# A change to a kernel

A Trainium2 kernel in Tile. Each change is traced through the code before it is run; then its result is given, and at the end why.

## The inputs

From the reference program:

~~~python
D_MODEL = 1024
BATCH = 1
SEQ = 128
DEPTH = 1
DEC_BATCH = 1
DEC_SEQ = 2048
PAST_LEN = 128
GRID_W = 64
MIX_WIDTH = D_MODEL
A_WIDTH = MIX_WIDTH // 2
B_WIDTH = MIX_WIDTH - A_WIDTH
HEAD_DIM = 64
A_HEADS = A_WIDTH // HEAD_DIM
DECAY_LORA = 64
ICLR_LORA = 64
IN_WIDTH = 4 * A_WIDTH + 4 * B_WIDTH
IN_SPLITS = tuple(int(s) for s in np.cumsum([A_WIDTH] * 4 + [B_WIDTH] * 3))
NORM_EPS = 1e-6
GN_EPS = 64e-5
kernel_name = "bidir_rwkv7_shortconv_hybrid_dit_step"
_drawn_inputs = setup_inputs
def setup_inputs(seed: int = 0) -> dict:
    key = jax.random.key(seed)
    ks = jax.random.split(key, 32)
    f32 = jnp.float32
    L = DEPTH
    def nrm(k, shape, s):
        return jax.random.normal(k, shape, f32) * s
    return {
        "x_prompt": nrm(ks[0], (BATCH, SEQ, D_MODEL), 1.0),
        "x_sample": nrm(ks[1], (DEC_BATCH, DEC_SEQ, D_MODEL), 1.0),
        "c": nrm(ks[2], (DEC_BATCH, D_MODEL), 1.0),
        "state_wkv": nrm(ks[3], (DEC_BATCH, DEPTH, 2, A_HEADS, HEAD_DIM, HEAD_DIM), 0.5),
        "c_ctx": nrm(ks[4], (D_MODEL,), 1.0),
        "w_ada": nrm(ks[5], (L, D_MODEL, 3 * D_MODEL), 0.5 * D_MODEL ** -0.5),
        "b_ada": nrm(ks[6], (L, 3 * D_MODEL), 0.02),
        "norm_g": 1.0 + nrm(ks[7], (L, D_MODEL), 0.02),
        "w_in": nrm(ks[8], (L, D_MODEL, IN_WIDTH), D_MODEL ** -0.5),
        "shift_mu": jax.random.uniform(ks[9], (L, 3, A_WIDTH), f32),
        "decay_w0": jax.random.uniform(ks[10], (L, 2, A_WIDTH), f32, -4.0, 1.0),
        "decay_down": nrm(ks[11], (L, 2, D_MODEL, DECAY_LORA), D_MODEL ** -0.5),
        "decay_up": nrm(ks[12], (L, 2, DECAY_LORA, A_WIDTH), 0.5 * DECAY_LORA ** -0.5),
        "iclr_bias": nrm(ks[13], (L, 2, A_WIDTH), 0.5),
        "iclr_down": nrm(ks[14], (L, 2, D_MODEL, ICLR_LORA), D_MODEL ** -0.5),
        "iclr_up": nrm(ks[15], (L, 2, ICLR_LORA, A_WIDTH), 0.5 * ICLR_LORA ** -0.5),
        "kk_scale": 0.85 + nrm(ks[16], (L, A_WIDTH), 0.05),
        "ka_scale": 1.0 + nrm(ks[17], (L, A_WIDTH), 0.05),
        "bonus_rk": nrm(ks[18], (L, A_WIDTH), 0.1),
        "gn_w": 1.0 + nrm(ks[19], (L, A_WIDTH), 0.02),
        "gn_b": nrm(ks[20], (L, A_WIDTH), 0.02),
        "conv_w": nrm(ks[21], (L, 3, B_WIDTH), 3.0 ** -0.5),
        "w_out": nrm(ks[22], (L, MIX_WIDTH, D_MODEL), MIX_WIDTH ** -0.5),
        "final_g": 1.0 + nrm(ks[23], (D_MODEL,), 0.02),
    }
def setup_inputs(seed=0):
    import zlib
    import numpy as np
    out = dict(_drawn_inputs(seed))
    spreads = {}
    factors = {'state_wkv': 8.0, 'gn_w': 8.0, 'gn_b': 8.0, 'final_g': 2.904}
    for name, (base, spread) in spreads.items():
        noise = np.random.default_rng([zlib.crc32(name.encode()), seed]).standard_normal(out[name].shape)
        drawn = base * np.exp(spread * noise) if base else spread * noise
        out[name] = __import__('jax').numpy.asarray(drawn.astype(out[name].dtype))
    for name, factor in factors.items():
        out[name] = (out[name] * factor).astype(out[name].dtype)
    return out
~~~

## The kernel

This version passes the check below. Parts that the changes do not touch are left out, as marked.

~~~python
import numpy as np
from contextlib import ExitStack
import concourse.bass as bass
from concourse import mybir
from concourse.masks import make_identity
F32 = mybir.dt.float32
F32R = mybir.dt.float32r
BF16 = mybir.dt.bfloat16
AF = mybir.ActivationFunctionType
ALU = mybir.AluOpType
PSUM = bass.MemoryType.PSUM
DRAM = bass.MemoryType.DRAM
# ... lines 13 to 22 left out
OPS = dict(al0=0, rh0=1, ka0=2, be0=3, be1=0, ka1=1, rh1=2, al1=3)
class Ctx:
    pass
class Pool:
    def __init__(self, K, name, side, bufs=1, space=None):
        kw = dict(space=space) if space else {}
# ... lines 29 to 32 left out
def phase1(K):
    nc, tc, A, S = K.nc, K.tc, K.A, K.S
    V, G, P, T = nc.vector, nc.gpsimd, nc.scalar, nc.tensor
# ... lines 36 to 47 left out
    nc.sync.dma_start(vec[:], A["vec"])
    ones = tp.tile([128, 128], F32, tag="pv", name="ones", bufs=1)
    nc.sync.dma_start(ones[:], A["cst"][:, 0:128])
# ... lines 51 to 62 left out
    def ts(o, i, s1, s2=None, o0=ALU.mult, o1=ALU.add, eng=V):
        if s2 is None:
# ... lines 65 to 79 left out
    def load_up():
        raw = ta_.tile([128, 2, 2, 512], F32, tag="x", name="upraw", bufs=1)
        for h in range(2):
            nc.sync.dma_start(raw[h * 64:h * 64 + 64], A["wup"].rearrange("n (d p) c -> p n d c", d=2))
# ... lines 84 to 91 left out
    def load_w(cb):
        w = wp.tile([128, 2, 8, 128], F32R, tag="w", name=f"w{cb}_{K.u()}", bufs=4)
# ... lines 94 to 96 left out
        raw = wp.tile([128, 8, 128], F32, tag="wr", name=f"wr{cb}_{K.u()}", bufs=2)
        nc.sync.dma_start(raw[:], A["win"][cb])
        P.copy(w[:, 0], raw[:])
# ... lines 100 to 103 left out
    def make_h(j, x):
        t0, n = BLK[j]
        xt, rt = x
# ... lines 107 to 109 left out
        for k in range(8):
            if k == 4:
                yield
            gs, sh = gsh[k // 4]
            for a, b, s in segs:
                c = slice(a, b)
                V.scalar_tensor_tensor(xt[:, k, c], xt[:, k, c], gs[:, k % 4, s:s + 1], rt[:, c], ALU.mult, ALU.mult)
                P.activation(hh[:, 0, k, c], xt[:, k, c], AF.Identity, bias=sh[:, k % 4, s:s + 1])
                V.scalar_tensor_tensor(hh[:, 1, k, c], xt[:, k, c], sh[:, k % 4, s:s + 1], hh[:, 0, k, c].bitcast(F32), ALU.add, ALU.subtract)
        yield
    def dense(w, hh, n, nm):
        ps = pmm.tile([128, 384], F32, tag="mm", name=f"mm{nm}_{K.u()}")
# ... lines 122 to 135 left out
    def load_x(j, pool=ta_, tag="x"):
        t0, n = BLK[j]
        xt = pool.tile([128, 8, 384], F32, tag=tag, name=f"x{j}")
        nc.sync.dma_start(xt[:, :, :n], A["xt"].rearrange("(k p) t -> p k t", p=128)[:, :, t0:t0 + n])
        return xt
    scp = cp.tile([128, 8, 32], F32, name="scp")
    G.memset(scp[:], 0.0)
    V.tensor_copy(scp[:, :, 0:2], sc[:])
    sel = cp.tile([128, 2], F32, name="sel")
    nc.sync.dma_start(sel[:], A["cst"][:, 512:514])
    def mod_rows(ps, wt, ks):
        for i, k in enumerate(ks):
            q = 32 * (k % 4)
            T.matmul(ps[q:q + 32, :], scp[:, k, :], wt[:, i, :], start=k < 4, stop=k >= 4)
    def parts_of(t_, n, nm, eng):
        hi = ta_.tile([128, 384], F32R, tag="hsh", name=f"hsh{nm}", bufs=1)
        lo = ta_.tile([128, 384], F32R, tag="vt", name=f"hsl{nm}", bufs=1)
        P.copy(hi[:, :n], t_[:, :n])
        eng.tensor_tensor(lo[:, :n], t_[:, :n], hi[:, :n].bitcast(F32), ALU.subtract)
        return hi, lo
    def part_sum(o, t_, n, nm, eng=G):
        hi, lo = parts_of(t_, n, nm, eng)
# ... lines 158 to 161 left out
    def norm(j, xt, eng=G):
# ... lines 163 to 165 left out
        for k in range(1, 8):
            sq = ta_.tile([128, 384], F32, tag="t", name=f"sqx{j}_{k}", bufs=2)
# ... lines 168 to 170 left out
        rt = ta_.tile([128, 384], F32, tag="kk", name=f"rt{j}", bufs=1)
        P.activation(rt[:, :n], ps[:, :n], AF.Sqrt, bias=eps[:], scale=1.0 / 1024)
        for c in range(0, n, 128):
            V.reciprocal(rt[:, c:c + 128], rt[:, c:c + 128])
        return xt, rt
# ... lines 176 to 181 left out
    def first_products(ws, ks):
        n = BLK[0][1]
        if ks[0] == 0:
            psf.extend(pmm.tile([128, 384], F32, tag="mm", name=f"mmf{i}_{K.u()}") for i in range(len(ws)))
# ... lines 186 to 188 left out
    for i, b in enumerate((0, 2, 1, 3)):
        pr = pmm.tile([128, 512], F32, tag="mm", name=f"psrow{b}")
        for k2 in range(2):
            wt = hsl[i][:, k2 * 4:k2 * 4 + 4] if i < 3 else hsl[k2 + 1][:, 8:12]
            nc.sync.dma_start(wt, A["wada"][b][:, k2 * 4:k2 * 4 + 4])
# ... lines 194 to 201 left out
        rows = tp.tile([128, 512], F32, tag="pv", name=f"modrow{b}", bufs=1)
        V.tensor_copy(rows[:], pr[:])
# ... lines 204 to 206 left out
        for cb in range(4):
            T.matmul(psm[hf][:, b // 2 * 4 + cb, :], rows[:, cb * 128:(cb + 1) * 128], sel[:], start=True, stop=True)
        if b >= 2:
            gs = cp.tile([128, 4, 2], F32, name=f"gs{hf}")
            sh = cp.tile([128, 4, 2], F32, name=f"sh{hf}")
            ad = lambda v: vec[:, v + hf * 4:v + hf * 4 + 4].unsqueeze(2).broadcast_to((128, 4, 2))
            V.tensor_tensor(sh[:], psm[hf][:, 0:4, :], ad(V_BSH), ALU.add)
            V.tensor_tensor(gs[:], psm[hf][:, 4:8, :], ad(V_BSC), ALU.add)
            V.scalar_tensor_tensor(gs[:], gs[:], 1.0, ad(V_NG), ALU.add, ALU.mult)
            gsh.append((gs, sh))
        if i == 0:
            xb[0] = norm(0, x0, V)
        if i == 1:
            h0 = make_h(0, xb[0])
            next(h0)
            xb[1] = norm(1, x1, V)
            first_products(wlora, range(4))
    next(h0)
# ... lines 225 to 229 left out
    for t_ in rawl:
        G.memset(t_[:, :, 0:1], 0.0)
        G.memset(t_[:, :, 65:66], 0.0)
    for t_ in rawc:
        G.memset(t_[:, 0:1], 0.0)
        G.memset(t_[:, 129:130], 0.0)
    NPP = 1
    pp = [[ca.tile([128, 6, 65], F32, name=f"pp{d}_{i}") for i in range(NPP)] for d in range(2)]
    for d in range(2):
        for t_ in pp[d]:
            G.memset(t_[:, :, 64 * d:64 * d + 1], 1.0)
    carry = cp.tile([128, 2, 3, 64], F32, name="vcarry")
    cnt = dict(raw=0, rawc=0, pp=0)
# ... lines 243 to 248 left out
    def shifted(ps, j, mi, g, nm, bufs=2):
# ... lines 250 to 253 left out
        P.copy(rp[:, :R, 1:65], ps[:, lo:n].rearrange("p (r c) -> p r c", c=64))
        q1 = tp.tile([128, 384], F32, tag="q1", name=f"q1{nm}_{K.u()}", bufs=2)
        P.activation(q1[:, :n], ps[:, :n], AF.Identity, scale=dcol(D_MU1 + mi * 4 + g))
        s = tp.tile([128, 384], F32, tag="sh", name=f"sh{nm}_{K.u()}", bufs=2)
        G.tensor_tensor(s[:, lo:n].rearrange("p (r c) -> p r c", c=64), rp[:, :R, 0:64], rp[:, :R, 2:66], ALU.add)
        if lo:
            rc = rot(rawc, "rawc")
            P.copy(rc[:, 1:129], ps[:, 0:128])
            V.tensor_tensor(s[:, 0:128], rc[:, 0:128], rc[:, 2:130], ALU.add)
        o = ta_.tile([128, 384], F32, tag=f"o{nm}", name=f"o{nm}_{K.u()}", bufs=bufs)
        V.scalar_tensor_tensor(o[:, :n], s[:, :n], dcol(D_MUH + mi * 4 + g), q1[:, :n], ALU.mult, ALU.add)
        return o
    def spill(name, g, j, t_, nm):
        t0, n = BLK[j]
        dst = S[f"ops{name[2]}"][OPS[name]] if name in OPS else S[name]
        nc.sync.dma_start(dst[g * 128:(g + 1) * 128, t0:t0 + n], t_[:, :n])
    def groupA(g, j, ws, hh, lw, pre):
        t0, n = BLK[j]
        nch = n // 64
        tl = lambda tag, b=1: (tp if tag == "sg" else ta_).tile([128, 384], F32, tag=tag, name=f"{tag}_{g}_{j}_{K.u()}", bufs=b)
# ... lines 274 to 278 left out
        pss = part_sum(onr, sq, n, f"s{g}_{j}")
# ... lines 280 to 288 left out
        for d in range(2):
            cs = slice(g * 128, g * 128 + 128)
            def lup(which):
                ps = pmm.tile([128, 384], F32, tag="mm", name=f"up{which}_{K.u()}")
# ... lines 293 to 331 left out
            kds.append(kd)
# ... lines 333 to 335 left out
        psb = part_sum(onr, bs, n, f"b{g}_{j}")
        vS = shifted(dense(wv, hh, n, "v"), j, 2, g, "v", 1)
        psv = pax.tile([128, 3, 128], F32, tag="ax", name=f"psv{g}_{j}")
        for i in range(n // 128):
            T.transpose(psv[:, i, :], vS[:, i * 128:(i + 1) * 128], idt[:])
        vt = ta_.tile([128, 3, 128], F32, tag="vt", name=f"vt{g}_{j}", bufs=1)
        c0 = 1 if lat_off(j) else 0
        if c0:
            P.copy(vt[:, 0], psv[:, 0])
        heads = lambda x: x[:, c0:n // 128].rearrange("p i (h c) -> p i h c", h=2)
        m = n // 128 - c0
        mn = ta_.tile([128, 3, 2], F32, tag="vmean", name=f"vmean{g}_{j}", bufs=1)
        V.tensor_reduce(mn[:, :m], heads(psv), mybir.AxisListType.X, ALU.add)
        V.scalar_tensor_tensor(heads(vt), mn[:, :m].unsqueeze(3).broadcast_to((128, m, 2, 64)), -1.0 / 64, heads(psv), ALU.mult, ALU.add)
        nc.sync.dma_start(S["vt"][t0:t0 + n, g * 128:(g + 1) * 128].rearrange("(a p) c -> p a c", p=128), vt[:, :n // 128])
        psg = dense(wg, hh, n, "g")
        tg = tl("sg", 2)
        P.activation(tg[:, :n], psg[:, :n], AF.Tanh, scale=0.5)
        sg = tg
        V.scalar_tensor_tensor(sg[:, :n], tg[:, :n], 1.0, psg[:, :n], ALU.add, ALU.mult)
        spill("sg", g, j, sg, "sg")
        q = tl("sp", 4)
        V.tensor_tensor(q[:, :n], psb[:, :n], vS[:, :n], ALU.mult)
        V.scalar_tensor_tensor(q[:, :n], q[:, :n], dcol(D_GBH + g), sg[:, :n], ALU.add, ALU.mult)
        spill("q", g, j, q, "q")
    def groupB(g, j, ws, hh):
# ... lines 362 to 364 left out
        tl = lambda tag, b=1: tp.tile([128, 384], F32, tag=tag, name=f"{tag}_{g}_{j}_{K.u()}", bufs=b)
# ... lines 366 to 369 left out
        P.copy(ct[:, :n], psc[:, :n])
# ... lines 371 to 379 left out
        else:
            pv = tp.tile([128, 8, 64], F32, tag="pv", name=f"pv{g}_{j}", bufs=1)
            V.tensor_tensor(pv[:, 2:2 + R, :], r3(ct[:, lo:n]), r3(psu[:, lo:n]), ALU.mult)
        psg = dense(wg, hh, n, "gb")
        tg = tl("sg", 2)
        P.activation(tg[:, :n], psg[:, :n], AF.Tanh, scale=0.5)
        sg = tg
        V.scalar_tensor_tensor(sg[:, :n], tg[:, :n], 1.0, psg[:, :n], ALU.add, ALU.mult)
# ... lines 388 to 394 left out
        if not vert:
# ... lines 396 to 399 left out
            V.tensor_tensor(o[:, :n], o[:, :n], sg[:, :n], ALU.mult)
# ... lines 401 to 403 left out
        bsv = tp.tile([128, 7, 64], F32, tag="bsv", name=f"bsv{g}_{j}", bufs=1)
        V.tensor_tensor(bsv[:, 1:1 + R, :], r3(sg[:, lo:n]), r3(psb[:, lo:n]), ALU.mult)
        if lo:
            V.tensor_tensor(o[:, 0:128], o[:, 0:128], sg[:, 0:128], ALU.mult)
            V.tensor_tensor(yb[:, 0:128], o[:, 0:128], psb[:, 0:128], ALU.mult)
            nc.sync.dma_start(S["mixT"][512 + g * 128:640 + g * 128, 0:128], yb[:, 0:128])
        gi = g - 2
        first = j == 0
        last = j == 5
        if first:
            V.memset(pv[:, 1, :], 0.0)
            r0 = 2
        else:
            cr = carry[:, gi]
# ... lines 418 to 422 left out
        ov = tp.tile([128, 7, 64], F32, tag="ob", name=f"ov{g}_{j}", bufs=1)
# ... lines 424 to 430 left out
        else:
            V.tensor_copy(carry[:, gi, 0:2, :], pv[:, R:R + 2, :])
            V.tensor_copy(carry[:, gi, 2, :], bsv[:, R, :])
# ... lines 434 to 436 left out
    def gate_rows():
        for b in range(2):
            pr = pmm.tile([128, 512], F32, tag="mm", name=f"psgr{b}")
            for k2 in range(4):
                wt = wp.tile([128, 2, 512], F32, tag="wr", name=f"wgate{b}{k2}", bufs=2)
                nc.sync.dma_start(wt[:], A["wada"][4 + b][:, k2 * 2:k2 * 2 + 2])
                mod_rows(pr, wt, (k2 * 2, k2 * 2 + 1))
                yield
            rows = tp.tile([128, 512], F32, tag="pv", name=f"gaterow{b}", bufs=1)
            P.copy(rows[:], pr[:])
            pg = pmm.tile([2, 512], F32, tag="mm", name=f"psgate{b}")
            T.matmul(pg[:], sel[:], rows[:], start=True, stop=True)
            gr = tp.tile([2, 512], F32, tag="pv", name=f"gate{b}", bufs=1)
            nc.sync.dma_start(gr[:], A["bgate"][:, b * 512:(b + 1) * 512].broadcast_to((2, 512)))
# ... lines 451 to 453 left out
    def run(gen):
        for _ in gen:
            pass
    def lora_down(j, wd, wi, pre):
        n = BLK[j][1]
        nm = j % 2
        lw = [ta_.tile([128, 384], F32R, tag=f"lw{i}_{nm}", name=f"lw{i}_{j}") for i in range(4)]
        for which, (w, fn) in enumerate(((wd, AF.Tanh), (wi, AF.Copy))):
            ps = pre[which] if pre else dense(w, hs[j], n, f"l{which}")
            f = ta_.tile([128, 384], F32, tag="sq", name=f"lf{which}_{j}", bufs=1)
            P.activation(f[:, :n], ps[:, :n], fn)
            for d in range(2):
                a, b = slice(d * 64, d * 64 + 64), slice(64 - d * 64, 128 - d * 64)
                t_ = lw[which * 2 + d]
                V.tensor_copy(t_[a, :n], f[a, :n])
                V.tensor_tensor(t_[b, :n], f[a, :n], t_[a, :n].bitcast(F32), ALU.subtract)
        return lw
    for t3, js in enumerate(THIRD):
# ... lines 472 to 474 left out
        for j in js:
            if j not in hs:
                if t3 == 0:
                    pre[0] = psf[2:]
                    ws = ws0 + [load_w(cb) for cb in (8, 12)]
                    nc.sync.dma_start(smask[:], A["cst"][:, 128:512])
# ... lines 481 to 484 left out
        for g in range(4):
            if t3 or g:
                ws = [load_w(cb + g) for cb in (4, 0, 8, 12)]
            for j in js:
                groupA(g, j, ws, hs[j], lws[j], pre.pop(j, None))
# ... lines 490 to 494 left out
        for g in range(4):
            ws = [load_w(cb + g) for cb in (20, 24, 28, 16)]
            for j in js:
                groupB(g, j, ws, hs[j])
                for _ in range(4 if t3 == 2 else 1):
                    next(early, None)
# ... lines 501 to 504 left out
        for _ in early:
# ... lines 506 to 508 left out
def layout(I):
# ... lines 510 to 515 left out
    win = np.ascontiguousarray(w.reshape(8, 128, 34, 128).transpose(2, 1, 0, 3))
    wup = np.stack([f("decay_up")[0].reshape(128, 512), f("iclr_up")[0].reshape(128, 512)])
    wada = np.ascontiguousarray(f("w_ada")[0].reshape(8, 128, 6, 512).transpose(2, 1, 0, 3))
    b = f("b_ada")[0]
    rows = [f("shift_mu")[0].reshape(-1), f("decay_w0")[0].reshape(-1), f("iclr_bias")[0].reshape(-1), f("kk_scale")[0],
            f("ka_scale")[0], f("bonus_rk")[0], f("gn_w")[0], f("gn_b")[0], f("conv_w")[0].reshape(-1), f("norm_g")[0],
            b[:1024], b[1024:2048], f("c")[0], f("c_ctx")]
    vec = np.ascontiguousarray(np.concatenate(rows).reshape(NV, 128).T)
    cst = np.zeros((128, 519), np.float32)
    cst[:64, :64] = 1
    cst[64:, 64:128] = 1
    for s in range(2):
        cst[s::32, 512 + s] = 1
        cst[np.arange(128) // 32 % 2 == s, 514 + s] = 1
    odd = np.arange(128) // 16 % 2
    cst[:, 516], cst[:, 517], cst[:, 518] = 1 - odd, odd, odd - 1
    cst[:, 128:512] = (np.arange(384) % 64 != 0).astype(np.float32)
    return dict(x=x, xt=xt, win=win, wup=wup, wada=wada, vec=vec, cst=cst)
SCR = {}
for _d in range(2):
    SCR[f"ops{_d}"] = (4, 512, NT)
# ... lines 537 to 546 stand in the diff
    D = nc.sync.dma_start
    MF, MG, ME = (0, 1), (0, 1), (2, 3)
    B = Ctx()
    O = Ctx()
    O.scaled = None
    def setup_first():
        O.r0 = Pool(K, "p2r0", "right")
        O.rI = Pool(K, "p2rI", "right")
        O.r1 = Pool(K, "p2r1", "right")
        O.pm = Pool(K, "p2m", "right", 2, PSUM)
        B.msk = O.r0.tile([128, 4, 128], F32, name="msk")
        B.mkg = O.r0.tile([128, 2, 128], F32, name="mkg")
        for i, j in enumerate((0, 2, 4, 5)):
            D(B.msk[:, i], A["msk"][:, j, 0:128])
        for i, j in enumerate((1, 3)):
            D(B.mkg[:, i], A["msk"][:, j, 64:192])
        B.I2 = O.r0.tile([128, 64], F32, name="I2")
        D(B.I2[:], A["i2"])
        B.idt = O.r0.tile([128, 128], F32, name="idt2")
        D(B.idt[:], A["idt"])
        B.hm = O.r0.tile([128, 2], F32, name="hm")
        D(B.hm[:], A["cst"][:, 514:516])
        B.ph = O.r0.tile([128, 3], F32, name="ph")
        D(B.ph[:], A["cst"][:, 516:519])
        B.slots = []
        for i in range(2):
            new_slot(O.r0)
        B.rr = ring(O.r1, 2, [128, 5, 8, 64], "rr", presetR)
    def new_slot(pool):
        i = len(B.slots)
        B.slots.append([tuple(pool.tile([128, 8, w], F32, tag=f"{n}{i}{d}", name=f"{n}{i}{d}", bufs=1) for n, w in (("F", 128), ("GA", 128), ("Q", 64))) for d in range(2)])
    def spare(i, name, dt):
        tags = ["F10", "GA10", "F11", "GA11", "F00", "F01", "GA00", "GA01"]
        if i >= 8:
            return O.rI.tile([128, 1024], dt, tag="ab", name=name, bufs=2)
        return O.r0.tile([128, 1024], dt, tag=tags[i], name=name, bufs=1)
    def setup_rest():
        O.l0 = Pool(K, "p2l0", "left")
        O.l1 = Pool(K, "p2l1", "left")
        O.p2 = Pool(K, "p2s", "left", 2, PSUM)
        O.pS = Pool(K, "p2S", "left", 4, PSUM)
        O.r2 = Pool(K, "p2r2", "right")
        new_slot(O.r2)
        cp = O.l0
        vec = cp.tile([128, 4], F32, name="vec2")
        D(vec[:], A["vec"][:, V_GW:V_GW + 4])
        B.gwh = cp.tile([128, 4], F32, name="gwh")
        V.tensor_scalar(B.gwh[:], vec[:], 0.5, None, ALU.mult)
        B.geps = cp.tile([128, 1], F32, name="geps")
        V.memset(B.geps[:], 64e-5)
# ... lines 597 to 604 stand in the diff
    def ring(pool, n, shape, name, init=None):
        l = [pool.tile(shape, F32, name=f"{name}{i}") for i in range(n)]
# ... lines 607 to 616 stand in the diff
            if k in ON_DVE:
                V.tensor_scalar(dst, src, -1.0, None, ALU.mult)
            else:
                P.activation(dst, src, AF.Copy, scale=-1.0)
        else:
            (V.tensor_copy if k in ON_DVE else P.copy)(dst, src)
    def zero(t_):
        G.memset(t_[:], 0.0)
    i2b = lambda n: B.I2[:].unsqueeze(1).broadcast_to((128, n, 64))
    def presetR(t_):
        V.tensor_copy(t_[:, 4], i2b(8))
    def presetS(t_):
        for hd in range(2):
            V.tensor_copy(t_[0:64, 0, hd], B.I2[0:64].unsqueeze(1).broadcast_to((64, 8, 64)))
    def tl(shape, tag, b, pool=None, dt=F32):
        return (pool or O.l0).tile(shape, dt, tag=tag, name=f"{tag}_{K.u()}", bufs=b)
    stages = []
    for p in range(4):
        for b in range(4):
            stages.append([(0, [(p, 2 + 8 * b + u) for u in range(8)], b), (1, [(p, 2 + 8 * (3 - b) + u) for u in range(8)], 3 - b)])
    stages.insert(15, [(d, [(u // 2, u % 2) for u in range(8)], None) for d in range(2)])
    def load(dst, d, k, units, part):
        a, b = part.start, part.stop
        p, c0 = units[0]
        n = len(units)
        src = S[f"ops{d}"][k]
        if p == units[-1][0]:
            D(dst[part], src[p * 128 + a:p * 128 + b, c0 * 64:(c0 + n) * 64].rearrange("p (u t) -> p u t", t=64))
        else:
            src = src[p * 128:(p + n // 2) * 128, 0:128].rearrange("(g p) t -> p g t", p=128)[part]
            for u in range(2):
                D(dst[part].rearrange("p (g u) t -> p u g t", u=2)[:, u], src[:, :, u * 64:u * 64 + 64])
    def load_v(dst, units):
        if units[0][0] == units[-1][0]:
            p, c0 = units[0]
            D(dst.rearrange("t u h v -> t u (h v)"), S["vt"][c0 * 64:(c0 + 8) * 64, p * 128:(p + 1) * 128].rearrange("(u t) c -> t u c", t=64))
        else:
            for u in range(2):
                D(dst.rearrange("t (g u) h v -> t u g (h v)", u=2)[:, u], S["vt"][u * 64:u * 64 + 64, :].rearrange("t (g c) -> t g c", g=4))
    H0, H1, FULL = slice(0, 64), slice(64, 128), slice(0, 128)
    def load_stk(t_, g, k):
        p, c0 = g.units[0]
        src = S[f"ops{g.d}"][k]
        if p == g.units[-1][0]:
            D(t_[0:64, 1].rearrange("c h u t -> c h (u t)"), src[p * 128:p * 128 + 128, c0 * 64:(c0 + 8) * 64].rearrange("(h c) t -> c h t", h=2))
            return
        for i in range(4):
            D(t_[0:64, 1, :, 2 * i:2 * i + 2].rearrange("c h u t -> c h (u t)"), src[i * 128:i * 128 + 128, c0 * 64:(c0 + 2) * 64].rearrange("(h c) t -> c h t", h=2))
    def half(g, n):
        h = n if g.d == 0 else 1 - n
        return slice(h * 4, h * 4 + 4)
    def partL(s, gis=(0, 1)):
        if s not in sts:
            sts[s] = Ctx()
            sts[s].g = []
        st = sts[s]
        for gi in gis:
            d, units, blk = stages[s][gi]
            g = Ctx()
            st.g.append(g)
            g.d, g.units, g.blk = d, units, blk
            g.rr = B.rr()
            if blk is None:
                for k in range(4):
                    load(g.rr[:, k], d, k, units, FULL)
            else:
                p, c0 = units[0]
# ... lines 684 to 695 stand in the diff
                        for e, er in enumerate((H0, H1)):
                            u = 2 * a + e
                            T.matmul(dst(h, a, er), w[hr_, u, :], x(hr_, u), start=True, stop=True)
            def banks(nm):
                return [O.pm.tile([128, 4, 128], F32, tag="m", name=f"ps{nm}{s}_{gi}_{h}") for h in range(2)]
            def transposes():
                ps = banks("Q")
                tiles(lambda h, a, er: ps[h][er, a, 0:64], rr[:, 3], lambda hr_, u: rr[hr_, 4, u, :])
                for h in range(2):
                    copy("q", g.Q[:, h * 4:h * 4 + 4], ps[h][:, :, 0:64])
            def product(dst, w, x, mask, nm, c0):
                ps = banks(nm)
                tiles(lambda h, a, er: ps[h][er, a, :].rearrange("p (a b) -> p a b", b=64), w, lambda hr_, u: x[hr_, :, u, :])
                for h in range(2):
                    if c0:
                        copy("f", dst[:, h * 4:h * 4 + 4, 0:c0], ps[h][:, :, 0:c0])
                    V.tensor_tensor(dst[:, h * 4:h * 4 + 4, c0:], ps[h][:, :, c0:], mask[:, c0:].unsqueeze(1).broadcast_to((128, 4, 128 - c0)), ALU.mult)
            def blocks():
# ... lines 714 to 724 stand in the diff
        zt = st.zt = tl([128, 16, 32], "zt", 2, O.rI)
        zf = zt[:].rearrange("p a b -> p (a b)")
        tmp = tl([128, 512], "ztmp", 1, O.rI)
        dg = tl([128, 16], "dgp", 1, O.rI)
        G.memset(zt[:], 0.0)
        G.tensor_copy(zf[:, 0:512:34], B.ph[:, 0:1].broadcast_to((128, 16)))
        G.tensor_copy(dg[:], ab[:].rearrange("p j i -> p (j i)")[:, 1:1024:66])
        G.tensor_scalar(zf[:, 1:512:34], dg[:], B.ph[:, 2:3], B.ph[:, 1:2], ALU.mult, ALU.add)
        tv = tmp[:].rearrange("p (j m) -> p j m", m=16)
        G.tensor_tensor(tv, ab[:, :, 0:32:2], dg[:].unsqueeze(1).broadcast_to((128, 32, 16)), ALU.mult)
        G.tensor_tensor(ab[:, :, 1:32:2], ab[:, :, 1:32:2], tv, ALU.subtract)
        for m in range(15):
            j, kn, n = 2 * m, m + 1, 30 - 2 * m
            tv = tmp[:, :kn * 2 * n].rearrange("p (q r i) -> p q r i", r=2, i=n)
            G.tensor_tensor(tv, ab[:, j:j + 2, j + 2:32].unsqueeze(1).broadcast_to((128, kn, 2, n)),
                            zt[:, :kn, j:j + 2].unsqueeze(3).broadcast_to((128, kn, 2, n)), ALU.mult)
# ... lines 741 to 765 stand in the diff
            tc.add_manual_dep(r.ins, O.scaled.name, mybir.DependencyInfo(mybir.DependencyClass.NoSync, mybir.DependencyReason.DATA), reason="order")
        V.transpose(zd[:], zr[:])
# ... lines 768 to 774 stand in the diff
                T.matmul(pu[r1, u, :], st.g[u // 8].GA[r0, u % 8, 96:128], zr[r0, u, :], start=True, stop=True)
        for r0, r1 in rows:
            copy("u", B.bu[r1], pu[r1])
        yield
        pw = O.p2.tile([128, 16, 32], F32, tag="s", name=f"psW{s}")
        for u in range(16):
            for r0, r1 in rows:
                T.matmul(pw[r0, u, :], B.bu[r1, u, :], zd[r1, u, :], start=True, stop=True)
        for r0, r1 in rows:
            copy("n", zb[r0, :, 32:64], pw[r0], True)
        yield
    def partB(s, st):
        for gi, g in enumerate(st.g):
            pool, tag = (O.pm, "m") if gi and s < NST - 3 else (O.p2, "s")
            px = [pool.tile([128, 4, 128], F32, tag=tag, name=f"psX{s}_{gi}_{e}") for e in range(2)]
            for a in range(4):
                for e, er in enumerate((H0, H1)):
                    for hd, hr_ in enumerate((H0, H1)):
# ... lines 793 to 799 stand in the diff
                for gi, g in enumerate(st.g):
                    us = half(g, n)
                    k = (h2 if g.d == 0 else 1 - h2) * 2
                    pe = O.p2.tile([128, 2, 2, 128], F32, tag="s", name=f"psE{s}_{gi}_{n}{h2}")
                    for i in range(2):
                        for hd in range(2):
                            for b, r in enumerate((H0, H1)):
                                T.matmul(pe[r, i, hd, :].rearrange("p (b t) -> p b t", b=2), g.lt[:, b, hd, us.start + k + i], g.rt[:, :, hd, us.start + k + i], start=True, stop=True)
                    V.tensor_tensor(g.E[n][:, k:k + 2].rearrange("p a b c -> p (a b) c"), pe[:].rearrange("p a b c -> p (a b) c"),
                                    B.msk[:, ME[g.d]].unsqueeze(1).broadcast_to((128, 4, 128)), ALU.mult)
                yield
    ynew = {}
    sts = {}
    held = {}
    pend = []
    def partS(s, st, nxt):
        sp = {}
        for i in range(8):
            for gi, g in enumerate(st.g):
                d = g.d
                ctx = g.blk is None
                u = i % 4 * 2 + i // 4 if ctx else i
                u = u if d == 0 else 7 - u
                p, c = g.units[u]
                if ctx:
                    first = c == (0 if d == 0 else 1)
                    lastc = not first
                else:
                    first = c == (2 if d == 0 else 33)
                    lastc = c == (33 if d == 0 else 2)
                sv = g.sv
                n, k = (u // 4 if d == 0 else 1 - u // 4), u % 4
# ... lines 832 to 847 stand in the diff
                    for r in (H0, H1):
# ... lines 849 to 855 stand in the diff
                            held[gi] = tl([64, 2, 64], "held", 2)
                            dst = held[gi][:]
                        else:
                            dst = nxt.g[gi].sv[0:64, 0 if d == 0 else 7]
                    else:
                        dst = sv[0:64, u + (1 if d == 0 else -1)]
                    r = V.tensor_tensor(dst, sp[gi][0:64, q], B.pc[0:64, d, 2 * p:2 * p + 2, c:c + 1].broadcast_to((64, 2, 64)), ALU.mult)
                    O.scaled = r.ins
                    if ctx and lastc:
                        D(S["nst"][:, d, 2 * p:2 * p + 2, :], so[:])
                if i % 4 == 3:
                    outputs(g.units[0][0], g.blk, m, sp[gi])
            yield
# ... lines 869 to 875 stand in the diff
        if m in there:
            V.tensor_tensor(y[r], src, y[r], ALU.add)
        else:
            copy("o", y[r], src)
        there.append(m)
        if len(there) == 4:
            ynew.pop((p, blk))
            pend.append(finish(p, blk, y))
    def finish(p, blk, y):
        t0 = NCTX + 512 * blk if blk is not None else 0
        sg = tl([128, 512], "sg", 1)
        if blk is None:
            parts = [(pp_, slice(pp_ * 128, pp_ * 128 + 128)) for pp_ in range(4)]
        else:
            parts = [(p, slice(0, 512))]
        def fetch(nm, t_):
            if blk is None:
                D(t_[:].rearrange("p (g t) -> p g t", t=128), S[nm][:, 0:128].rearrange("(g p) t -> p g t", p=128))
            else:
                D(t_[:], S[nm][p * 128:(p + 1) * 128, t0:t0 + 512])
        fetch("sg", sg)
        heads = lambda x: x.rearrange("p q (h v) -> p (q h) v", h=2)
        per_head = lambda x: x[:].unsqueeze(2).broadcast_to((128, 8, 64))
        if blk is None:
            mn = tl([128, 8], "ymn", 1)
            V.tensor_reduce(mn[:], heads(y[:]), mybir.AxisListType.X, ALU.add)
            V.scalar_tensor_tensor(heads(y[:]), per_head(mn), -1.0 / 64, heads(y[:]), ALU.mult, ALU.add)
        w = tl([128, 4, 128], "w", 1)
        P.activation(w[:], y[:], AF.Square)
# ... lines 905 to 910 stand in the diff
        V.tensor_tensor(heads(y[:]), heads(y[:]), per_head(ss), ALU.mult)
        q = tl([128, 512], "w", 1)
        fetch("q", q)
        yield
        pt = O.p2.tile([128, 512], F32, tag="s", name=f"psT{K.u()}")
        idm = B.idt[:]
        for i in range(4):
            if blk is None:
                dst = pt[:, i * 128:i * 128 + 128]
            else:
# ... lines 921 to 927 stand in the diff
        V.tensor_tensor(o[:], o[:], q[:], ALU.add)
        if blk is None:
            D(S["mixT"][0:512, 0:128].rearrange("(g p) t -> p g t", p=128), o[:].rearrange("p (g t) -> p g t", t=128))
        else:
            D(S["mixT"][p * 128:(p + 1) * 128, t0:t0 + 512], o[:])
        K.mixed[blk] = K.mixed.get(blk, 0) + 1
        yield
    K.mixed = {}
    def first(s):
        partL(s)
        yield from partM(s, sts[s])
        partI(s, sts[s])
    def early():
        setup_first()
        for s in range(2):
            yield from first(s)
# ... lines 944 to 958 stand in the diff
            if s == NST - 3:
# ... lines 960 to 966 stand in the diff
                O.r1.close()
                K.weights()
                tail = K.ahead()
            own, bb = bb, partB(s + 1, nxt) if nxt else iter(())
            gens = dict(b=own, B=bb, W=partW(s + 1, nxt) if nxt else iter(()), U=partU(s + 1, nxt) if nxt else iter(()),
                        M=partM(s + LA, sts[s + LA]) if s + LA < NST else iter(()))
            if s == NST - 1:
                run(own)
                O.l1.close()
                run(tail)
                tail = K.tail()
            if s >= NST - 2:
# ... lines 979 to 986 stand in the diff
                        next(gens[c], None)
                    elif c in "lr" and s + LA + 1 < NST:
# ... lines 989 to 994 stand in the diff
            for _ in f:
                pass
        for p in (O.pS, O.p2):
            p.close()
        K.rest(tail)
        for p in (O.l0, O.rI, O.r0):
            p.close()
    K.early, K.main, K.spare = early, main, spare
def layout2(I):
    f = lambda n: np.asarray(I[n], np.float32)
    st0 = np.ascontiguousarray(f("state_wkv")[0, 0].transpose(3, 0, 1, 2))
    r = np.arange(64)
    one = np.ones((64, 64), np.float32)
    m = np.ones((128, 6, 192), np.float32)
    row, col = r[:, None], r[None, :]
    for i, c in enumerate([col < row, col >= row, col <= row, col > row]):
        b = np.concatenate([one, c.astype(np.float32)], 1)
        m[:64, i, :128], m[64:, i, :128] = b, b
    for i in (1, 3):
        m[:, i, 128:160] = (np.arange(128) % 64 < 32)[:, None]
# ... lines 1015 to 1018 left out
    return dict(st0=st0, msk=m, i2=i2, idt=np.eye(128, dtype=np.float32))
SCR2 = dict(nst=(64, 2, 8, 64))
def phase3(K):
    nc, tc, A, S = K.nc, K.tc, K.A, K.S
    V, G, P, T = nc.vector, nc.gpsimd, nc.scalar, nc.tensor
    D = nc.sync.dma_start
    O = Ctx()
# ... lines 1026 to 1030 left out
    def load_k(k, hi, lo, eng):
        raw = O.r.tile([128, 1024], F32, tag="raw", name=f"woraw{k}", bufs=2)
        D(raw[:], A["wout"][k * 128:(k + 1) * 128, :])
        P.copy(hi[:], raw[:])
        eng.tensor_tensor(lo[:], raw[:], hi[:].bitcast(F32), ALU.subtract)
        wk[k] = (hi, lo)
    def load_m(pool, i, ks, b):
        t0 = i * 128
        a = "c" if ks is CONV else "a"
        mx = O.r.tile([128, 4, 128], F32, tag="raw", name=f"mx{a}{i}", bufs=2)
        D(mx[:], S["mixT"].rearrange("(k p) t -> p k t", p=128)[:, ks[0]:ks[0] + 4, t0:t0 + 128])
        mh = pool.tile([128, 4, 128], F32R, tag=f"mh{a}", name=f"mh{a}{i}", bufs=b)
        ml = pool.tile([128, 4, 128], F32R, tag=f"ml{a}", name=f"ml{a}{i}", bufs=b)
        P.copy(mh[:], mx[:])
        V.tensor_tensor(ml[:], mx[:], mh[:].bitcast(F32), ALU.subtract)
        return mh, ml
    def products(ps, ms, cs, ks, start, stop):
        mh, ml = ms
        for n, k in enumerate(ks):
# ... lines 1050 to 1053 left out
    HALF = [slice(0, 512), slice(512, 1024)]
    def weights():
        O.r = Pool(K, "p3r", "right")
        O.pr = Pool(K, "p3pr", "right", 2, PSUM)
        O.pu = O.pr
# ... lines 1059 to 1061 left out
    def ahead():
        for i in AHEAD:
# ... lines 1064 to 1066 left out
            for h in range(2):
                ps = O.pr.tile([128, 512], F32, tag="u", name=f"psa{i}_{h}")
                products(ps, ms, HALF[h], CONV, True, True)
                P.copy(z0[i][:, HALF[h]], ps[:])
                yield
    def tail():
        O.l = Pool(K, "p3l", "left")
        for k in ATT:
            load_k(k, *[K.spare((8, 9, 4, 5, 0, 1, 2, 3)[k * 2 + n], f"wo{a}{k}", F32R) for n, a in enumerate("hl")], G)
        gb = O.l.tile([128, 2, 1024], F32, name="gb")
        for s in range(2):
            D(gb[:, s], S["gate"][s:s + 1, :].broadcast_to((128, 1024)))
        fg = O.l.tile([128, 1024], F32, name="fg")
        D(fg[:], A["fg"].broadcast_to((128, 1024)))
        eps = O.l.tile([128, 1], F32, name="eps3")
        V.memset(eps[:], 1e-6)
        yield
        def tl(shape, tag, i, dt=F32, b=2):
            return O.l.tile(shape, dt, tag=tag, name=f"{tag}{i}", bufs=b)
        for i in TILES:
# ... lines 1087 to 1091 left out
            D(xt[:], A["x"][t0:t0 + 128, :])
# ... lines 1093 to 1097 left out
            for n, cs in enumerate(HALF):
                ps = O.pu.tile([128, 512], F32, tag="u", name=f"psu{i}_{cs.start}")
# ... lines 1100 to 1107 left out
                (V if last else G).tensor_tensor(z[:, cs], z[:, cs], xt[:, cs], ALU.add)
# ... lines 1109 to 1112 left out
            for cs in HALF if last else [slice(0, 1024)]:
                V.scalar_tensor_tensor(z[:, cs], z[:, cs], ss[:, 0:1], fg[:, cs], ALU.mult, ALU.mult)
                D(S["y"][t0:t0 + 128, cs], z[:, cs])
            yield
    def rest(gen):
        O.pl = Pool(K, "p3pl", "left", 6, PSUM)
        O.pu = O.pl
        for _ in gen:
# ... lines 1121 to 1124 left out
def layout3(I):
    f = lambda n: np.asarray(I[n], np.float32)
    return dict(wout=np.ascontiguousarray(f("w_out")[0]), bgate=np.ascontiguousarray(f("b_ada")[:, 2048:]),
                fg=np.ascontiguousarray(f("final_g")[None]))
def build(nc, tc, A, outs):
    K = Ctx()
    K.nc, K.tc, K.A = nc, tc, A
# ... lines 1132 to 1136 left out
    K.S = dict(outs)
# ... lines 1138 to 1145 left out
def kernel(**inputs):
# ... lines 1147 to 1149 left out
    L = {**layout(inputs), **layout2(inputs), **layout3(inputs)}
    nc = _bacc.Bacc("TRN2", target_bir_lowering=False, num_devices=1)
    arrays = {f"in_{k}": v for k, v in L.items()}
    A = {k: nc.dram_tensor(f"in_{k}", v.shape, F32, kind="ExternalInput").ap() for k, v in L.items()}
    outs = {"y": nc.dram_tensor("out_y", (NT, 1024), F32, kind="ExternalOutput").ap(),
            "nst": nc.dram_tensor("out_nst", (64, 2, 8, 64), F32, kind="ExternalOutput").ap()}
    with _tile.TileContext(nc, schedule_with_timeline_sim=True) as tc:
        build(nc, tc, A, outs)
    r = _run(nc, [arrays], core_ids=[0]).results[0]
    y, s = r["out_y"], r["out_nst"]
    return (y[None, :NCTX].copy(), y[None, NCTX:].copy(), np.ascontiguousarray(s.transpose(1, 2, 3, 0))[None, None])
~~~

## The check

Each version is built for the chip and then run in the instruction-level simulator with its race detector on. The run must end, and the outputs must be finite and agree with the reference within bounds. A version can fail by a data race, a semaphore race, a deadlock, NaN or inf, wrong values, a read of memory that it has not written, or a refusal by the build. The simulator fills memory that was never written with NaN and refuses most reads of bytes that still belong to an earlier tile. Tile gives a tile its slot at its first write; tiles of one tag take their slots in the order in which the code first writes them, while other ready work may be reordered; a deadlock over slots is found when the kernel is built.

## Change 1, to the kernel above

~~~diff
--- before.py
+++ after.py
@@ -537,10 +537,10 @@
     SCR[f"pc{_d}"] = (512, 34)
 SCR.update(vt=(NT, 512), sg=(512, NT), q=(512, NT), mixT=(1024, NT))
 NST = 17
-MORD = ("F", "GD", "Q")
+MORD = (("GD", 0), ("Q", 0), ("GD", 1), ("F", 0), ("Q", 1), ("F", 1))
 ON_DVE = ""
 LA = 3
-ORDER = ("bM", "bMW", "UUMW", "UMWl", "MBI", "BM", "B", "Br")
+ORDER = ("WbMUf", "WbMbMf", "fMUIlwf", "MfMr", "Bff", "Bfm", "ffZf", "Bf")
 def phase2(K):
     nc, tc, A, S = K.nc, K.tc, K.A, K.S
     V, G, P, T = nc.vector, nc.gpsimd, nc.scalar, nc.tensor
@@ -597,8 +597,9 @@
         B.pc = cp.tile([64, 2, 8, 34], F32, name="pc")
         for d in range(2):
             D(B.pc[:, d], S[f"pc{d}"].rearrange("(e c) n -> c e n", c=64))
-        B.lt = ring(O.l1, 2, [128, 2, 2, 8, 64], "stl", presetS)
-        B.rt = ring(O.l1, 2, [128, 2, 2, 8, 64], "str", presetS)
+        B.fs = ring(O.l1, 2, [128, 2, 2, 8, 64], "stf", presetS)
+        B.gs = ring(O.l1, 2, [128, 2, 2, 8, 64], "stg", presetS)
+        B.gs2 = ring(O.r2, 2, [128, 2, 2, 8, 64], "sth", presetS)
         B.bu = O.l1.tile([128, 16, 32], F32, name="bu")
         B.zb = O.l1.tile([128, 16, 64], F32, name="zb")
         zero(B.zb)
@@ -607,10 +608,10 @@
         if init:
             for t_ in l:
                 init(t_)
-        st = [0]
         def get():
-            st[0] += 1
-            return l[(st[0] - 1) % n]
+            l.append(l.pop(0))
+            return l[-1]
+        get.tiles = l
         return get
     def copy(k, dst, src, negate=False):
         if negate:
@@ -684,12 +685,12 @@
                 src = S[f"ops{d}"][:, p * 128:(p + 1) * 128, c0 * 64:(c0 + 8) * 64]
                 D(g.rr[:, 0:4].rearrange("p k u t -> p k (u t)"), src.rearrange("k p t -> p k t"))
     def partM(s, st):
-        st.dg = tl([128, 16, 32], "dg", 2, O.rI)
+        st.dg = tl([128, 16, 32], "dg", 1, O.rI)
         for gi, g in enumerate(st.g):
-            d = g.d
-            rr = g.rr
             g.F, g.GA, q = B.slots[s % LA][gi]
             g.Q = q[:]
+        def pieces(gi, g):
+            d, rr = g.d, g.rr
             def tiles(dst, w, x):
                 for a in range(4):
                     for h, hr_ in enumerate((H0, H1)):
@@ -714,11 +715,12 @@
                 V.scalar_tensor_tensor(st.dg[:, gi * 8:gi * 8 + 8], g.GA[:, :, 96:128], B.hm[:, 1:2], g.GA[:, :, 64:96], ALU.mult, ALU.add)
             F = lambda: product(g.F, rr[:, 0], rr[:, 4:1:-2], B.msk[:, MF[d]], "F", 64)
             GA = lambda: product(g.GA, rr[:, 3], rr[:, 1::-1], B.mkg[:, MG[d]], "G", 0)
-            ops = dict(Q=transposes, F=F, G=GA, D=blocks)
-            for piece in MORD:
-                for c in piece:
-                    ops[c]()
-                yield
+            return dict(Q=transposes, F=F, G=GA, D=blocks)
+        ops = [pieces(gi, g) for gi, g in enumerate(st.g)]
+        for piece, gi in MORD:
+            for c in piece:
+                ops[gi][c]()
+            yield
     def partI(s, st):
         ab = tl([128, 32, 32], "ab", 2, O.rI)
         V.transpose(ab[:].rearrange("p j i -> p i j"), st.dg[:].rearrange("p u i -> p i u").unsqueeze(2).broadcast_to((128, 32, 2, 16)))
@@ -741,25 +743,40 @@
             for r in range(2):
                 G.tensor_tensor(zt[:, :kn, j + 2:32], zt[:, :kn, j + 2:32], tv[:, :, r], ALU.subtract)
     def partW(s, st):
+        stack = lambda t_, b, e: t_[64:128, b].rearrange("p h u t -> p (h u) t")[:, e::2]
         for g in st.g:
-            g.lt, g.rt = B.lt(), B.rt()
-            g.fs, g.gs = (g.lt, g.rt) if g.d == 0 else (g.rt, g.lt)
-            g.E = [tl([128, 4, 2, 128], "E", 4) for _ in range(2)]
-            load_stk(g.fs, g, 2)
+            g.fs, g.gs = B.fs(), (B.gs2 if s % 2 and s < NST - 3 else B.gs)()
+            g.lt, g.rt = (g.fs, g.gs) if g.d == 0 else (g.gs, g.fs)
             load_stk(g.gs, g, 1)
-            g.sv = tl([128, 8, 2, 64], "sv", 4)
-            load_v(g.sv[64:128], g.units)
-        yield
-        stack = lambda t_, b, e: t_[64:128, b].rearrange("p h u t -> p (h u) t")[:, e::2]
         for g in st.g:
             for e, er in enumerate((H0, H1)):
                 copy("g", stack(g.gs, 1, e), g.GA[er, :, 0:64])
                 copy("h", stack(g.gs, 0, e), g.Q[er])
             yield
-    def partU(s, st):
-        rows = [(slice(sl * 64, sl * 64 + 32), slice(sl * 64 + 32, sl * 64 + 64)) for sl in range(2)]
-        zr = tl([128, 16, 32], "zr", 1, O.l1)
-        zd = tl([128, 16, 32], "zd", 1, O.l1)
+    def partw(s, st):
+        for g in st.g:
+            load_stk(g.fs, g, 2)
+            g.E = [tl([128, 4, 2, 128], "E", 4) for _ in range(2)]
+            g.sv = tl([128, 8, 2, 64], "sv", 4)
+            load_v(g.sv[64:128], g.units)
+            d, (p, c) = g.d, g.units[0 if g.d == 0 else 7]
+            if g.blk is None or c != (2 if d == 0 else 33):
+                continue
+            x = g.sv[0:64, 0 if d == 0 else 7]
+            D(x, A["st0"][:, d, 2 * p:2 * p + 2, :])
+            g.init = x
+    def partm(s, st):
+        for g in st.g:
+            x = getattr(g, "init", None)
+            if x is not None:
+                mn = tl([64, 2], "mn", 2)
+                V.tensor_reduce(mn[:], x, mybir.AxisListType.X, ALU.add)
+                V.tensor_scalar(mn[:], mn[:], -1.0 / 64, None, ALU.mult)
+                V.tensor_tensor(x, x, mn[:].unsqueeze(2).broadcast_to((64, 2, 64)), ALU.add)
+    rows = [(slice(sl * 64, sl * 64 + 32), slice(sl * 64 + 32, sl * 64 + 64)) for sl in range(2)]
+    def partZ(s, st):
+        zr = st.zr = tl([128, 16, 32], "zr", 1, O.l1)
+        zd = st.zd = tl([128, 16, 32], "zd", 1, O.l1)
         zb = B.zb
         r = V.transpose(zr[:].rearrange("p u (q h) -> p q h u", h=2), st.zt[:].rearrange("p q i -> p (q i)"))
         if O.scaled is not None:
@@ -768,7 +785,8 @@
         for r0, r1 in rows:
             copy("z", zb[r0, :, 0:32], zd[r0])
             copy("z", zb[r1, :, 32:64], zd[r1])
-        yield
+    def partU(s, st):
+        zr, zd, zb = st.zr, st.zd, B.zb
         pu = O.p2.tile([128, 16, 32], F32, tag="s", name=f"psU{s}")
         for u in range(16):
             for r0, r1 in rows:
@@ -793,7 +811,7 @@
                         T.matmul(px[e][hr_, a, :], B.zb[er, gi * 8 + hd * 4 + a, :], g.F[er, hd * 4 + a, :], start=True, stop=True)
             for e in range(2):
                 for hd, hr_ in enumerate((H0, H1)):
-                    copy("x" if hd else "y", g.fs[64:128, :, hd, e::2], px[e][hr_].rearrange("p a (b t) -> p b a t", b=2), True)
+                    copy("x", g.fs[64:128, :, hd, e::2], px[e][hr_].rearrange("p a (b t) -> p b a t", b=2), True)
             yield
         for n in range(2):
             for h2 in range(2):
@@ -832,16 +850,8 @@
                 m, q = (u % 2, u // 2) if ctx else (u // 4, u % 4)
                 if i == 0 and not ctx and gi in held:
                     G.tensor_copy(sv[0:64, u], held.pop(gi)[:])
-                if first:
-                    if ctx:
-                        G.memset(sv[0:64, u], 0.0)
-                    else:
-                        x = sv[0:64, u]
-                        D(x, A["st0"][:, d, 2 * p:2 * p + 2, :])
-                        mn = tl([64, 2], "mn", 2)
-                        V.tensor_reduce(mn[:], x, mybir.AxisListType.X, ALU.add)
-                        V.tensor_scalar(mn[:], mn[:], -1.0 / 64, None, ALU.mult)
-                        V.tensor_tensor(x, x, mn[:].unsqueeze(2).broadcast_to((64, 2, 64)), ALU.add)
+                if first and ctx:
+                    G.memset(sv[0:64, u], 0.0)
                 if i % 4 == 0:
                     sp[gi] = O.pS.tile([128, 4, 2, 64], F32, tag="S", name=f"psS{s}_{gi}_{i}")
                 for hd in range(2):
@@ -849,7 +859,7 @@
                         T.matmul(sp[gi][r, q, hd, :], g.E[n][:, k, hd, r], sv[:, u, hd, :], start=True, stop=True)
                 if not (lastc and not ctx):
                     if ctx and lastc:
-                        so = tl([64, 2, 64], "so", 2)
+                        so = tl([64, 2, 64], "so", 1)
                         dst = so[:]
                     elif (not ctx) and i == 7:
                         if nxt.g[gi].blk is None:
@@ -869,7 +879,7 @@
     def outputs(p, blk, m, ps):
         y, there = ynew.setdefault((p, blk), (None, []))
         if y is None:
-            y = tl([128, 4, 128], "y", 5)
+            y = tl([128, 4, 128], "y", 4)
             ynew[p, blk] = y, there
         r = slice(m * 64, m * 64 + 64)
         src = ps[64:128].rearrange("p q h v -> p q (h v)")
@@ -905,6 +915,7 @@
         yield
         ss = tl([128, 8], "yss", 2)
         V.tensor_reduce(ss[:], heads(w[:]), mybir.AxisListType.X, ALU.add)
+        yield
         P.activation(ss[:], ss[:], AF.Sqrt, bias=B.geps[:], scale=1.0 / 64)
         yield
         V.reciprocal(ss[:], ss[:])
@@ -921,7 +932,7 @@
                 dst = pt[:].rearrange("p (m q t) -> p m q t", m=2, q=4)[:, :, i]
             for r in (H0, H1):
                 T.matmul(dst[r], y[:, i, r], idm if blk is None else idm.rearrange("p (m t) -> p m t", m=2), start=True, stop=True)
-        o = tl([128, 512], "yo", 1)
+        o = sg
         for g_, cs in parts:
             V.scalar_tensor_tensor(o[:, cs], pt[:, cs], B.gwh[:, g_:g_ + 1], sg[:, cs], ALU.mult, ALU.mult)
         yield
@@ -944,15 +955,19 @@
     def main():
         setup_rest()
         run = lambda gen: [None for _ in gen]
+        partZ(0, sts[0])
         run(partW(0, sts[0]))
+        partw(0, sts[0])
+        partm(0, sts[0])
         run(first(2))
         partL(LA)
         run(partU(0, sts[0]))
         bb = partB(0, sts[0])
-        for _ in range(4):
+        for _ in range(3):
             next(bb)
+        partZ(1, sts[1])
         tail = iter(())
-        order = tc.manual_schedule(engines={mybir.EngineType.PE})
+        order = tc.manual_schedule(engines={mybir.EngineType.PE, mybir.EngineType.DVE, mybir.EngineType.Activation})
         for s in range(NST):
             if s == 0:
                 order.__enter__()
@@ -960,7 +975,7 @@
                 order.__exit__(None, None, None)
             st = sts.pop(s)
             nxt = sts.get(s + 1)
-            todo = [pend.pop(0) for _ in range(len(pend) if s > NST - 4 else min(1, len(pend)))]
+            todo = [pend.pop(0) for _ in range(len(pend))]
             if s == NST - 3:
                 O.pm.close()
                 O.r2.close()
@@ -979,8 +994,6 @@
                 for f in todo:
                     run(f)
             for i, _ in enumerate(partS(s, st, nxt)):
-                for f in todo[:1] if s < NST - 3 else todo:
-                    next(f, None)
                 next(tail, None)
                 for c in ORDER[i]:
                     if c in gens:
@@ -989,6 +1002,15 @@
                         partL(s + LA + 1, ("lr".index(c),))
                     elif c == "I" and s + LA < NST:
                         partI(s + LA, sts[s + LA])
+                    elif c == "w" and nxt:
+                        partw(s + 1, nxt)
+                    elif c == "m" and nxt:
+                        partm(s + 1, nxt)
+                    elif c == "Z" and s + 2 < NST:
+                        partZ(s + 2, sts[s + 2])
+                    elif c == "f":
+                        while todo and next(todo[0], 1):
+                            todo.pop(0)
             for f in todo:
                 run(f)
         for f in pend:
~~~

### Trace

1. The hunks, in the diff's order.
 - `MORD` becomes (piece, group) pairs, and `ORDER` is rewritten with new letters f, w, m, Z.
 - The `lt`/`rt` rings become `fs`, `gs` (pool l1) and `gs2` (pool r2), two tiles each, 8 KiB per partition per tile.
 - `ring` rotates its list and exposes `get.tiles`.
 - `dg` goes from 2 buffers to 1; `partM` interleaves the two groups.
 - `partW` keeps the gs load and the copies; the fs load, E, sv and the v load go to `partw`, with the first-state DMA. `partm` centres that state.
 - `partZ` is split from `partU`; the "y" copy key becomes "x".
 - `partS` loses its state load; `so` 2→1, `y` 5→4; `finish` gains a yield and sets `o = sg`.
 - `main`: new preamble, three partB steps instead of four, manual order on PE, DVE and Activation, `todo` takes all of `pend`, new letter handlers.

2. `partM`: is dg of one buffer, or the rr ring, overrun? M letters per stage: one at i=0, two at i=1, one at i=2, two at i=3, six for six pieces. By `I` at i=2 the pieces GD0, Q0, GD1, F0 have run, so both halves of dg are written before `partI` transposes them. The next dg is written in the next stage, after that read. `l` at i=2 reloads group 0's rr after F0, its last reader; `r` at i=3 comes after F1. The M, I, l, r order closes this.

3. `partZ`/`partU`/`zb`. `Z` at i=6 makes zr, zd and zb for s+2. Stage s+1 reads zb in the X products of partB, which are B letters at i=4 and i=5, before Z. `partU(s+1)` steps at i=0 and i=2, using zd from the previous stage's Z. The preamble runs partZ(0), partU(0), three partB steps (X0, X1, first E), then partZ(1). Each zb reader precedes the next writer in the trace, so one zb buffer is enough.

4. The first state. `c != (2 if d == 0 else 33)` with `units[0]` or `units[7]`: for b=0, d=0 gives c=2; d=1 has 3-b=3, c=2+24+7=33. The DMA goes to sv slot 0 or 7, where `partS` starts at i=0 (u=0 or 7). `partm` at i=5 centres it one stage ahead; the preamble does so for stage 0. The context stage takes `continue` and keeps its memset. At other stages, `nxt.g[gi].sv` is written at i=7, after `w` at i=2 created it, except across the context stage, where `held` carries the state into stage 16. Every state slot has a writer.

5. `y` with four buffers. At b=0 there are two new y, at b=1 two more: four live. At b=2 blocks 2 and 1 complete, and their finishes run within stage b=3. At the next b=0 two pending plus two new make four; those two finish by the end of that stage. At s=15 the finishes run before `partS` (`if s >= NST - 2`), leaving two, and the context adds one. Four hold.

6. `finish`. `next(todo[0], 1)` gives None on a yield and 1 at the end, so the loop advances one step and moves to the next finish only when one is exhausted. `o = sg` is an elementwise in-place operation on the same slice, then q is added and stored. The next sg tile waits for that store. Only one finish is open at a time.

7. The fs ring. Both groups take one tile each per stage, so the same two tiles serve every stage. `w` at i=2 loads fs of s+1; stage s last reads fs in its own partB, letters `b`: one at i=0 and two at i=1. All three remaining E steps (six steps minus three B letters at i=4, 5, 7) are traced before i=2. Closed.

8. The gs ring: is gs of s+1 written before stage s has finished reading its gs? `ORDER[0]` is "WbMUf", with W before b, so the write does come first, and only a different tile protects it. The choice is `(B.gs2 if s % 2 and s < NST - 3 else B.gs)()`, NST-3 = 14.
 - Stage 0: gs; stage 1: gs2; stage 2: gs. Neighbours differ.
 - Stage 13: odd and below 14, gs2. Stage 14: gs.
 - Stage 15: odd, but 15 < 14 is false, so gs. Stage 16: gs.
Stages 14, 15 and 16 share the two gs tiles. Each call rotates a list of two, so group 0 gets the same tile at 14 and at 15, and group 1 likewise.

9. The trip at s=14. `own` is partB(14), of which three steps were traced at s=13 (B at i=4, 5, 7: X0, X1, n0h0). Remaining: n0h1, n1h0, n1h1. At i=0 the first `next` of partW(15) runs `load_stk(g.gs, g, 1)` for both groups into `t_[0:64, 1]`, and copies group 0's GA and Q into partitions 64 to 127 of its gs. Only then does `b` trace n0h1: `T.matmul(pe..., g.lt[:, b, hd, ...], g.rt[:, :, hd, ...])`, where gs is `rt` for d=0 and `lt` for d=1. It reads stage 15's context operands together with stage 14's fs.
At i=1, W precedes b again, so group 1's copies also land before n1h0 and n1h1.

10. Does any line avoid this? The `s == NST - 3` branch closes pm, r2 and r1, calls weights and sets tail; it does not drain `own`. `run(own)` is only under `s == NST - 1`. `get.tiles` has no user in the printed phase 2. Ending the manual order at this point does not help: the trace itself puts the write before the read, so dependencies tracked from it give the reads stage 15's bytes, in order and without a race. All the bytes are written and finite, from the preset, DMA and copies.

11. Same at s=15: partW(16) overwrites gs before the remaining partB(15) steps read it, so the context E is wrong too, which reaches `nst`.

12. Size: in stage 14, units 2 to 7 of each direction's sequence use wrong E for head pair p=3, blocks 2 and 1; the carried state goes on into stage 16. Group normalisation rescales y and `gn_w` is scaled by 8, so the error is of the order of the signal.

13. Space: r2 grows by 16 KiB for gs2, while dg, y, so and yo shrink. Manual order on DVE and Activation may in principle deadlock, but the slots traced above are released in order.

14. Weighing: the gs reuse at stages 14 to 16 is in the trace order itself and certain on every schedule; it raises no error, only finite wrong numbers. A space refusal or a cycle under the manual order is only possible. The forecast is that the run ends and the comparison fails.

Verdict before the run: it gives wrong values (chance of passing: 5 in 100).

### Result

The version produced NaN or inf.

~~~text
NonfiniteError: psS14_0_4_18050 has 4 nan elements, 0.048828125%
~~~

## Trying a fix

Steps 8 and 9 found it. In `psS14_0_4`, 14 is the stage, 0 the group and 4 the `partS` step; 4 NaN of 8192 elements is one `[64, 2, 64]` state read. E mixed from two stages likely overflowed through the carried state. `own` must finish before `partW`.

~~~diff
--- before.py
+++ after.py
@@ -986,6 +986,7 @@
             gens = dict(b=own, B=bb, W=partW(s + 1, nxt) if nxt else iter(()), U=partU(s + 1, nxt) if nxt else iter(()),
                         M=partM(s + LA, sts[s + LA]) if s + LA < NST else iter(()))
+            if s >= NST - 3:
+                run(own)
             if s == NST - 1:
-                run(own)
                 O.l1.close()
                 run(tail)
~~~

At s=14 and s=15 the three remaining E steps are now traced before `partW` refills the two shared gs tiles; s=16 keeps its drain. Earlier stages still alternate. The E steps need only two `O.p2` banks in turn and four E slots whose old readers are traced already, so no space is added. The remaining risk is that the overflow is not the only source of the NaN, or that a later fault was hidden. Chance of passing: 87 in 100.

The patched version passed the check.

The run confirms the cure: with `own` drained first, the check passes, and no NaN remains. The 4 in `psS14_0_4` names the step that made the tile; the tile serves steps 4 to 7, so the message does not fix at which of them the read stood. It does not show the overflow itself, whose magnitudes rest on left-out lines; the patched version was not run on a chip. It gives up, at stages 14 and 15, the interleaving of the three E steps with the state products. Issuing each `b` before the first `W` in those stages' order is another place.

## Why change 1 failed

The deciding rule is in the code: with two tiles and two calls a stage, each group gets its old tile back, and trace order fixes which bytes a read finds. Before the change `ORDER` traced its last `b` ahead of the first `W`, in "bMW", with only two steps left over. A chip running the failing order would use the same wrong operands.

The trace in hindsight. Steps 8 and 9 reached the fault. Step 10's "All the bytes are written and finite" holds for the operands, but the trace went on to take finite operands to mean finite results. Step 12 leaned on "Group normalisation rescales y", and step 14 concluded "only finite wrong numbers", with no test of the range.

Normalisation acts on y in `finish`, after the recurrence. The printed `partS` feeds `sp[gi]`, times `B.pc`, back through `sv` into the next product with no printed bound, so wrong E can compound unit by unit. The E step also multiplies `pe` by a mask, where an infinity times 0 would give NaN. That should have put NaN or inf beside wrong values in the forecast; step 14's forecast that the run ends was false as well. How large the mismatched factors become rests on lines left out.

Step 11's second overwrite, `partW(16)` against partB(15), follows from the same lines. The failing run stopped at a stage 14 read and does not show its effect. The patched version removes it too, since its drain also runs at stage 15.

To carry over. When a ring alternates between two sets of tiles only up to some stage, run the last stages by hand against the issue order. If the stale operand enters a recurrence, ask whether the values stay in fp32 range before calling the error finite.
